# A change to a kernel

A Trainium2 kernel in raw Bass. Each change is traced through the code before it is run; then its result is given, and at the end why.

## The inputs

From the reference program:

~~~python
D_MODEL = 1024
BATCH = 1
SEQ = 512
DEPTH = 1
CHUNK = 64
Q_BLOCK = 128
D_CONV = D_MODEL // 2
CONV_WIDTH = 31
N_DIFF_HEADS = 4
DIFF_HEAD_DIM = 64
VALUE_HEAD_DIM = 2 * DIFF_HEAD_DIM
D_ATTN = N_DIFF_HEADS * VALUE_HEAD_DIM
D_IN = 2 * D_CONV + 3 * D_ATTN
REL_BUCKETS = 32
REL_MAX_DIST = 128
N_EXPERTS = 32
TOP_K = 4
D_FF = D_MODEL
SWIGLU_LIMIT = 7.0
SWIGLU_ALPHA = 1.702
MOE_BLOCK = 128
EPS = 1e-5
kernel_name = "hybrid_conv_diffattn_moe_block"
_drawn_inputs = setup_inputs
def setup_inputs(seed: int = 0) -> dict:
    key = jax.random.key(seed)
    ks = jax.random.split(key, 21)
    f32 = jnp.float32
    def nrm(k, shape, scale):
        return jax.random.normal(k, shape, f32) * scale
    return {
        "x": nrm(ks[0], (BATCH, SEQ, D_MODEL), 1.0),
        "norm_mix_g": 1.0 + nrm(ks[1], (DEPTH, D_MODEL), 0.02),
        "w_in": nrm(ks[2], (DEPTH, D_MODEL, D_IN), D_MODEL ** -0.5),
        "conv_w": nrm(ks[3], (DEPTH, CONV_WIDTH, D_CONV), CONV_WIDTH ** -0.5),
        "conv_b": nrm(ks[4], (DEPTH, D_CONV), 0.01),
        "conv_ln_g": 1.0 + nrm(ks[5], (DEPTH, D_CONV), 0.02),
        "conv_ln_b": nrm(ks[6], (DEPTH, D_CONV), 0.01),
        "q_norm_g": 1.0 + nrm(ks[7], (DEPTH, 2, DIFF_HEAD_DIM), 0.02),
        "k_norm_g": 1.0 + nrm(ks[8], (DEPTH, 2, DIFF_HEAD_DIM), 0.02),
        "lambda_qk": nrm(ks[9], (DEPTH, 4, DIFF_HEAD_DIM), 0.1),
        "subln_g": 1.0 + nrm(ks[10], (DEPTH, VALUE_HEAD_DIM), 0.02),
        "rel_bias": nrm(ks[11], (REL_BUCKETS, N_DIFF_HEADS), 0.5),
        "w_out": nrm(ks[12], (DEPTH, D_CONV + D_ATTN, D_MODEL), (D_CONV + D_ATTN) ** -0.5),
        "norm_ffn_g": 1.0 + nrm(ks[13], (DEPTH, D_MODEL), 0.02),
        "router_w": nrm(ks[14], (DEPTH, D_MODEL, N_EXPERTS), D_MODEL ** -0.5),
        "router_b": nrm(ks[15], (DEPTH, N_EXPERTS), 0.01),
        "w_gate_up": nrm(ks[16], (DEPTH, N_EXPERTS, D_MODEL, 2 * D_FF), D_MODEL ** -0.5),
        "b_gate_up": nrm(ks[17], (DEPTH, N_EXPERTS, 2 * D_FF), 0.01),
        "w_down": nrm(ks[18], (DEPTH, N_EXPERTS, D_FF, D_MODEL), D_FF ** -0.5),
        "b_down": nrm(ks[19], (DEPTH, N_EXPERTS, D_MODEL), 0.01),
    }
def setup_inputs(seed=0):
    import zlib
    import numpy as np
    out = dict(_drawn_inputs(seed))
    spreads = {}
    factors = {'conv_b': 3.393, 'conv_ln_b': 3.882, 'router_b': 3.047, 'b_gate_up': 8.0, 'b_down': 8.0}
    for name, (base, spread) in spreads.items():
        noise = np.random.default_rng([zlib.crc32(name.encode()), seed]).standard_normal(out[name].shape)
        drawn = base * np.exp(spread * noise) if base else spread * noise
        out[name] = __import__('jax').numpy.asarray(drawn.astype(out[name].dtype))
    for name, factor in factors.items():
        out[name] = (out[name] * factor).astype(out[name].dtype)
    return out
~~~

## The kernel

This version passes the check below. Parts that the changes do not touch are left out, as marked.

~~~python
import math
from contextlib import ExitStack
import concourse.bass as bass
from concourse import mybir
F32 = mybir.dt.float32
F32R = mybir.dt.float32r
I32 = mybir.dt.int32
U32 = mybir.dt.uint32
ALU = mybir.AluOpType
ACT = mybir.ActivationFunctionType
AX = mybir.AxisListType
P = 128
S, D = 512, 1024
T, KT = S // P, D // P
DC = 512
# ... lines 16 to 18 left out
E, TOPK, FF = 32, 4, 1024
# ... lines 20 to 30 left out
CW = 2048
RING, FRONT_RING, HI = 12, 6, 3
# ... lines 33 to 35 left out
UP, DOWN = 8, 4
# ... lines 37 to 53 left out
def build(nc, x, norm_mix_g, w_in, conv_w, conv_b, conv_ln_g, conv_ln_b, q_norm_g, k_norm_g,
# ... lines 55 to 57 left out
    with ctx:
        base = (nc.sbuf_base + 63) // 64 * 64
        def at(name, shape, dt, offset):
            return nc.alloc_sbuf_tensor_at(name, shape, dt, offset=base + offset)
        def sem(name):
            return ctx.enter_context(nc.semaphore(name))
# ... lines 64 to 66 left out
        c0 = (RING + HI) * CW * 4
        diag = at("diag", [P, PE_TAPS, P], F32, 4 * CW * 4)
        ident = at("ident", [P, P], F32, c0)
        tri = at("tri", [P, P], F32, c0 + 1024)
        inv_dc = at("inv_dc", [P, P], F32, c0 + 1536)
        ones = at("ones", [P, P], F32, c0 + 2048)
        tri_r = at("tri_r", [P, P], F32R, c0 + 512)
        ones_r = at("ones_r", [P, P], F32R, c0 + 1536)
# ... lines 75 to 86 left out
        eps, spare = vecs[:, 23:24], vecs[:, 29:30]
# ... lines 88 to 99 left out
        r0 = c0 + 7168
# ... lines 101 to 114 left out
        h1 = at("h1", [P, T, D], F32, r0)
# ... lines 116 to 131 left out
        qk_ss = at("qk_ss", [P, 2, 32], F32, c0 + 3072)
        qk_rstd = at("qk_rstd", [P, 2, 32], F32, c0 + 3328)
        att = at("att", [P, 2, 8], F32, c0 + 3584)
        inv_sum = at("inv_sum", [P, T * H], F32, c0 + 3648)
        hn = at("hn", [P, T, D], F32, r0 + 49152)
        hnT = at("hnT", [P, 2, KT * P], F32, r0 + 66048)
# ... lines 138 to 147 stand in the diff
        dest = at("dest", [P, T, TOPK], I32, k0 + 3456)
        payload = at("payload", [P, T, TOPK, 2], I32, k0 + 3520)
        idx8 = at("idx8", [P, 8], U32, k0 + 3776)
        top8 = at("top8", [P, T, 8], F32, k0 + 3808)
        f96 = at("f96", [P, 24], F32, k0 + 3936)
        slot0_i = at("slot0_i", [P, 4], I32, k0 + 4096)
# ... lines 154 to 156 left out
        pos = at("pos", [P, T, E], F32, r0 + 29696)
# ... lines 158 to 160 left out
        xg = at("xg", [P, D], F32, r0 + 16384)
# ... lines 162 to 164 left out
        aT_lo = at("aT_lo", [P, KT, P], F32R, r0 + 32768)
# ... lines 166 to 177 stand in the diff
        bias_rows = nc.dram_tensor("bias_rows", [H, P * REL], F32).ap()
        hn_rows = nc.dram_tensor("hn_rows", [S, D], F32).ap()
# ... lines 180 to 182 left out
        tab_loaded, gmix_loaded, small_loaded = sem("tab_loaded"), sem("gmix_loaded"), sem("small_loaded")
# ... lines 184 to 202 stand in the diff
        scores_done, max_ready, exp_done, pd_ready = (
# ... lines 204 to 211 left out
        out_done, h1_done, payload_made = sem("out_done"), sem("h1_done"), sem("payload_made")
        ss2_done, hn_ready, hnT_done, hnT_evac, logits_done = (
            sem("ss2_done"), sem("hn_ready"), sem("hnT_done"), sem("hnT_evac"), sem("logits_done"))
        top_ready, gate_exp, mask_ready, rank_done, pay_ready, rows_scattered = (
            sem("top_ready"), sem("gate_exp"), sem("mask_ready"), sem("rank_done"), sem("pay_ready"),
            sem("rows_scattered"))
        e96_ready, count_done, flag_ready, prefix_done, tables_ready, items_done, items_ready = (
            sem("e96_ready"), sem("count_done"), sem("flag_ready"), sem("prefix_done"), sem("tables_ready"),
            sem("items_done"), sem("items_ready"))
        bhl_hi, bhl_ready, bhl_moved, b_dn_loaded = sem("bhl_hi"), sem("bhl_ready"), sem("bhl_moved"), sem("b_dn_loaded")
# ... lines 222 to 228 left out
        lin_ready, sig_ready, act_ready = (
# ... lines 230 to 239 stand in the diff
        mask_copied = sem("mask_copied")
        out_stored = sem("out_stored")
# ... lines 242 to 253 left out
        MEAN, CENTRE, SQUARE, VARIANCE, DEVIATION, NORM, SILU, SPLIT, FIRST_TILE = 5, 5, 5, 6, 6, 7, 7, 8, 9
        TAPS_BESIDE = 5
# ... lines 256 to 261 stand in the diff
        FRONT_USES = [FRONT_SLOT.count(s) for s in range(RING)]
# ... lines 263 to 270 left out
        FIRST_HI = HI
# ... lines 272 to 274 left out
        def _(sp):
            for t in range(T):
                sp.dma_start(h1[:, t, :], x[t * P:(t + 1) * P, :]).then_inc(x_loaded[t], 16)
            for c in range(N_FRONT):
# ... lines 279 to 286 left out
                if c < 4:
                    first = (c % 2) * DC + (c // 2) * 256
# ... lines 289 to 295 left out
                sp.dma_start(ring[:, FRONT_SLOT[c], :].rearrange("p (k n) -> p k n", k=parts),
                             src.rearrange("(k p) n -> p k n", p=P)).then_inc(slot_loaded[FRONT_SLOT[c]], 16)
            def load_up(number, expert, k):
                sp.dma_start(ring[:, slot(number), :], w_gate_up[expert, k * P:(k + 1) * P, :]
                             ).then_inc(slot_loaded[slot(number)], 16)
            def load_down(number, expert, j):
# ... lines 302 to 307 stand in the diff
                    sp.wait_ge(hn_stored, 16 * T)
                if m == PER_ITEM - 2:
                    sp.wait_ge(bhl_ready, 2)
                if m == PER_ITEM - 1:
                    sp.wait_ge(bhl_moved, 16)
                if m >= PER_ITEM:
                    sp.wait_ge(chunk_used, chunk(0, m) - PER_ITEM + 1)
                elif m >= FRONT_RING:
                    last = max(c for c in range(N_FRONT) if FRONT_SLOT[c] == slot(m))
                    sp.wait_ge(chunk_used, last + 1)
# ... lines 318 to 321 left out
            sp.wait_ge(items_ready, 1)
# ... lines 323 to 344 left out
        def _(pool):
# ... lines 346 to 410 left out
            def gather(n, index):
# ... lines 412 to 417 left out
                pool.indirect_dma_start(
                    out=xg[:, :], out_offset=None, in_=hn_rows,
# ... lines 420 to 426 stand in the diff
                        in_=payload[:, t, j, :], in_offset=None, bounds_check=E * S - 1,
                        oob_is_err=False).then_inc(rows_scattered, 16)
            pool.wait_ge(logits_done, T)
            pool.wait_ge(bhl_ready, 2)
            pool.dma_start(b_hl[:, :], b_split[:, :]).then_inc(bhl_moved, 16)
# ... lines 432 to 438 left out
            pool.wait_ge(rows_scattered, 16 * T * TOPK)
# ... lines 440 to 448 left out
            def move_slots(b):
                steps = 4 * (b - 1)
                token, gate = slice(0, 1), slice(1, 2)
                COPY = nc.gpsimd.tensor_copy
                COPY(slots_moved[:, :, token], slots[:, 1:5, token]).then_inc(move_step, 1)
                COPY(slots_moved[:, :, gate].bitcast(F32), slots[:, 1:5, gate].bitcast(F32)).then_inc(move_step, 1)
                pool.wait_ge(move_step, steps + 2)
                pool.sem_inc(pool_passed, 1)
                COPY(slots[:, 0:4, token], slots_moved[:, :, token]).then_inc(move_step, 1)
                COPY(slots[:, 0:4, gate].bitcast(F32), slots_moved[:, :, gate].bitcast(F32)).then_inc(move_step, 1)
# ... lines 459 to 466 left out
            pool.wait_ge(first_slots[0], 16)
# ... lines 468 to 473 stand in the diff
            with pool.Fori(1, last) as b:
# ... lines 475 to 488 left out
        def _(act):
# ... lines 490 to 502 left out
            def hi_front(c):
                act.wait_ge(slot_loaded[FRONT_SLOT[c]], 16 * FRONT_SLOT[:c + 1].count(FRONT_SLOT[c]))
                if c >= HI:
                    act.wait_ge(chunk_used, c - HI + 1)
                nc.scalar.activation(whi[:, c % HI, :], ring[:, FRONT_SLOT[c], :], ACT.Copy).then_inc(hi_ready, 1)
# ... lines 508 to 578 left out
            qk_turned(1, 1)
# ... lines 580 to 585 stand in the diff
                act.wait_ge(max_ready, 2 * (i + 1))
# ... lines 587 to 590 left out
            def o_out(i):
# ... lines 592 to 594 left out
                act.wait_ge(inv_ready, i + 1)
                o = bank(VALUE_BANK + i % 2)[:, 0:DV]
                nc.scalar.activation(o_tok[:, qb, cols], o, ACT.Copy, scale=inv_sum[:, i:i + 1]).then_inc(o_evac, 1)
                nc.scalar.activation(o, o, ACT.Square, scale=inv_sum[:, i:i + 1],
                                     accum_out=so[:, i:i + 1]).then_inc(o_evac, 1)
            def square_centred():
                act.wait_ge(centred, 1)
                nc.scalar.activation(ln_tmp[:, :, :], acc[:, :, :], ACT.Square).then_inc(squared, 1)
            def deviation():
                act.wait_ge(var_done, 1)
                nc.scalar.activation(std[:, :], bank(SPARE_BANK), ACT.Sqrt, bias=eps).then_inc(std_done, 1)
            def silu():
# ... lines 607 to 609 left out
                                         scale=ln_g[:, c:c + 1]).then_inc(silu_done, 1)
# ... lines 611 to 617 stand in the diff
                if i == 0:
# ... lines 619 to 624 left out
                nc.scalar.activation(pdT[:, i % 2, 0:(qb + 1) * P], bank(TURN_BANK)[:, 0:(qb + 1) * P],
                                     ACT.Copy).then_inc(pdT_evac, 1)
# ... lines 627 to 630 left out
            if len(units) <= HI13:
                hi_front(13)
            o_out(len(units) - 1)
            act.wait_ge(o_evac, 2 * len(units))
            nc.scalar.activation(rstdo[:, :], so[:, :], ACT.Sqrt, bias=eps, scale=1.0 / DV).then_inc(o_std, 1)
# ... lines 636 to 649 stand in the diff
                act.wait_ge(act_step, T + t + 1)
                nc.scalar.activation(rstd2[:, t:t + 1], ss2[:, t:t + 1], ACT.Sqrt, bias=eps, scale=1.0 / D).then_inc(ss2_done, 1)
            def turned(t):
                act.wait_ge(hnT_done, t + 1)
                if t >= 2:
                    act.wait_ge(lgT_done, t - 1)
                nc.scalar.activation(hnT[:, t % 2, :], bank(0, 2), ACT.Copy).then_inc(hnT_evac, 1)
            def logits_out(t):
# ... lines 658 to 660 left out
                nc.scalar.activation(lgT[:, :], bank(LOGITS[t])[0:E, 0:P], ACT.Copy).then_inc(lgT_evac, 1)
# ... lines 662 to 664 left out
            def gates_exp(t):
                act.wait_ge(top_ready, t + 1)
                nc.scalar.activation(gates[:, t, 0:4], top8[:, t, 0:4], ACT.Exp, bias=gates[:, t, 4:5],
                                     accum_out=gates[:, t, 5:6]).then_inc(gate_exp, 1)
            def hi_item(body, number):
                act.wait_ge(slot_loaded[slot(number)], loads(body, number))
# ... lines 671 to 687 stand in the diff
            logits_out(2)
# ... lines 689 to 695 stand in the diff
            gates_exp(2)
            hi_item(0, 2)
            gates_exp(3)
            def xgT_out(n):
                for half in range(2):
                    act.wait_ge(xgT_done, 2 * n + half + 1)
                    nc.scalar.activation(xT_hi[:, half * 4:half * 4 + 4, :], bank(6 + half), ACT.Copy).then_inc(xgT_hi, 1)
# ... lines 703 to 715 left out
            def y_out(n, used, place=0):
# ... lines 717 to 719 left out
                nc.scalar.activation(y_sb[:, :], bank(4, 2), ACT.Copy,
                                     scale=slots[:, place, 1:2].bitcast(F32)).then_inc(y_ready, 1)
            def body(b, first=False):
# ... lines 723 to 729 left out
                for j in range(2):
                    hi_item(b, 2 * UP + j)
                sigmoid(b + 1)
                hi_item(b, 2 * UP + 2)
                xgT_out(b + 2)
                hi_item(b, 2 * UP + 3)
# ... lines 736 to 753 stand in the diff
# ... lines 754 to 765 left out
        def _(dve):
            steps = 0
            def link(ins):
                nonlocal steps
                steps += 1
                ins.then_inc(dve_step, 1)
                dve.wait_ge(dve_step, steps)
            TT = nc.vector.tensor_tensor
            TS = nc.vector.tensor_scalar
            STT = nc.vector.scalar_tensor_tensor
            COPY = nc.vector.tensor_copy
# ... lines 777 to 785 left out
            def lo_front(c):
                dve.wait_ge(hi_ready, c + 1)
                TT(wlo[:, FRONT_SLOT[c], :], ring[:, FRONT_SLOT[c], :], whi[:, c % HI, :].bitcast(F32),
                   ALU.subtract).then_inc(lo_ready, 1)
# ... lines 790 to 913 left out
            def centre():
                dve.wait_ge(mean_done, 1)
                TT(acc[:, :, :], acc[:, :, :], bank(SPARE_BANK).unsqueeze(1).to_broadcast([P, 4, S]), ALU.subtract).then_inc(centred, 1)
            def norm():
# ... lines 918 to 921 left out
            def conv_lo():
                dve.wait_ge(conv_hi, 1)
                TT(uT_lo[:, 0:4, :], ln_tmp[:, :, :], uT_hi[:, 0:4, :].bitcast(F32), ALU.subtract).then_inc(mix_conv, 1)
            def add_tile(j):
# ... lines 926 to 931 left out
                TT(h1[:, t, cols], bank(CONV_BANK[j]), h1[:, t, cols], ALU.add).then_inc(h1_conv, 1)
            def conv_end():
                conv(DVE_TAPS)
                add_pe_taps()
            def lam():
                dve.wait_ge(lam_exp, 1)
                link(TT(rlam[:, 1:2], lam2[:, 1:2], lam2[:, 0:1], ALU.subtract))
# ... lines 939 to 945 stand in the diff
                if i + 1 < len(units):
                    row_max(i + 1)
                if i > FIRST_TILE:
                    add_tile(i - FIRST_TILE - 1)
# ... lines 950 to 963 left out
            for t in range(T):
                cols = slice(t * P, (t + 1) * P)
                dve.wait_ge(oT_hi, t + 1)
                STT(out=uT_lo[:, 4:8, cols], in0=bank(t).rearrange("p (h c) -> p h c", h=H), scalar=sg,
                    in1=uT_hi[:, 4:8, cols].bitcast(F32), op0=ALU.mult, op1=ALU.subtract).then_inc(mix_attn, 1)
            lo_front(13)
            add_tile(2 * T - 1)
            def add_rest(t):
                if t < T - 1:
                    dve.wait_ge(out_done, t + 1)
                else:
                    dve.wait_ge(chunk_used, N_FRONT)
                if t == 0:
                    dve.wait_ge(h1_conv, 2 * T)
                TT(h1[:, t, :], bank(4 + 2 * (t % 2), 2), h1[:, t, :], ALU.add).then_inc(h1_done, 1)
            def normalise(t):
# ... lines 980 to 982 left out
# ... lines 983 to 992 stand in the diff
                link(nc.vector.max(out=top8[:, t, :], in_=lg[:, t, :]))
                TS(gates[:, t, 4:5], top8[:, t, 0:1], -1.0, None, ALU.mult).then_inc(top_ready, 1)
                link(nc.vector.max_index(out=idx8[:, :], in_max=top8[:, t, :], in_values=lg[:, t, :]))
                link(COPY(gates[:, t, 8:12], idx8[:, 0:4]))
                link(TT(ones_of, iota_e[:, :].unsqueeze(1).to_broadcast([P, TOPK, E]),
                        gates[:, t, 8:12].unsqueeze(2).to_broadcast([P, TOPK, E]), ALU.is_equal))
                link(nc.vector.tensor_reduce(out=mask[:, t, 0, :], in_=ones_of.rearrange("p j e -> p e j"),
                                             axis=AX.X, op=ALU.add))
                COPY(mask_r[:, t, :], mask[:, t, 0, :]).then_inc(mask_ready, 1)
                COPY(mask[:, t, 1:3, :], mask[:, t, 0:1, :].to_broadcast([P, 2, E])).then_inc(mask_copied, 1)
            def position(t):
                dve.wait_ge(rank_done, t + 1)
                if t == 0:
                    dve.wait_ge(e96_ready, 2)
                link(TT(pos[:, t, :], bank(RANKS[t])[:, 0:E], row_e[:, :], ALU.add))
                TS(sel_rows[:, t, :], place_no[:, 0, :], pos[:, t, 0:1], mask[:, t, 0, 0:1], ALU.is_equal,
                   ALU.mult).then_inc(rows_chosen, 1)
            def next_lists():
                for t in range(T):
# ... lines 1012 to 1035 stand in the diff
                   ALU.subtract).then_inc(lo_ready, 1)
            def split_xgT(n):
                for half in range(2):
# ... lines 1039 to 1069 stand in the diff
            lo_item(0, 1)
# ... lines 1071 to 1073 left out
            TS(slot0_i[:, 1:AHEAD], bank(4)[:, 497:496 + AHEAD], float(NOWHERE), None, ALU.add).then_inc(slot0_ready, 1)
# ... lines 1075 to 1079 left out
            def places():
                dve.wait_ge(prefix_done, 1)
                link(COPY(f96[0:96, 1:2], bank(4)[0:96, 128:129]))
                TS(f96[0:96, 4:20], iota_e[0:96, 0:16], f96[0:96, 1:2], f96[0:96, 0:1], ALU.is_equal,
                   ALU.mult).then_inc(tables_ready, 1)
                COPY(item_e[:, 0:E], iota_e[:, :]).then_inc(tables_ready, 1)
            def items():
                dve.wait_ge(items_done, 1)
                COPY(item_e[:, E:ITEMS], bank(5)[:, 128:144]).then_inc(tables_ready, 1)
                COPY(item_row_i[0:1, 0:E], row_e[0:1, :]).then_inc(tables_ready, 1)
                COPY(item_row_i[0:1, E:ITEMS], bank(5)[0:1, 160:176]).then_inc(tables_ready, 1)
                nc.vector.memset(item_row_i[0:1, ITEMS:PLACES], 0).then_inc(tables_ready, 1)
                for i in range(2):
                    TS(last_item_i[0:1, i:i + 1], bank(5)[0:1, 208:209], float(E - 1 - i), None, ALU.add).then_inc(tables_ready, 1)
                dve.wait_ge(flag_ready, 1)
                dve.wait_ge(tables_ready, 8)
                COPY(item_e_i[0:1, :], item_e[0:1, :]).then_inc(items_ready, 1)
# ... lines 1097 to 1118 left out
            def act_out(n):
# ... lines 1120 to 1123 left out
                STT(out=act_sb[:, :], in0=sig[:, :], scalar=SILU_LIMIT, in1=lin[:, :], op0=ALU.min,
                    op1=ALU.mult).then_inc(act_ready, 1)
            def body(b, first=False):
                if not first:
                    lo_item(b, UP + 0)
                if not first:
# ... lines 1130 to 1132 left out
                lo_item(b, UP + 3)
# ... lines 1134 to 1139 stand in the diff
                clip(b + 1)
                lo_item(b, 2 * UP + 2)
                split_xgT(b + 2)
                lo_item(b, 2 * UP + 3)
# ... lines 1144 to 1166 stand in the diff
            last = dve.value_load(last_item_i[0:1, 0:1], min_val=E - 1, max_val=ITEMS - 1)
# ... lines 1168 to 1176 left out
        def _(pe):
            MM = nc.tensor.matmul
# ... lines 1179 to 1198 left out
            for c in range(4):
# ... lines 1200 to 1205 left out
                for o in range(2):
                    if c == 1 and o == 1:
                        pe.wait_ge(brow_evac, 1)
                    for k in range(KT):
# ... lines 1210 to 1212 left out
                        ins = split_mm(bank(2 * c + o), W_hi[:, wc], W_lo[:, wc], uT_hi[:, k, :], uT_lo[:, k, :],
                                       first=(k == 0), last=(k == KT - 1))
# ... lines 1215 to 1224 left out
            for c in range(4, 10):
# ... lines 1226 to 1235 left out
                for o in range(4):
                    for kk in range(4):
                        k, cols = 4 * kh + kk, slice(o * P, (o + 1) * P)
                        wk = slice(kk * 512, (kk + 1) * 512)
                        ins = split_mm(bank(first_bank + o), uT_hi[:, k, cols], uT_lo[:, k, cols], W_hi[:, wk], W_lo[:, wk],
                                       first=(c % 2 == 0 and kk == 0), last=(c % 2 == 1 and kk == 3))
# ... lines 1242 to 1284 left out
            def half_rows(o, c, t, done):
                n, kh = W_OUT[c - 10]
                W_hi, W_lo = whi[:, c % HI, :], wlo[:, FRONT_SLOT[c], :]
                for kk in range(4):
                    k, cols, wk = 4 * kh + kk, slice(t * P, (t + 1) * P), slice(kk * 512, (kk + 1) * 512)
                    ins = split_mm(o, uT_hi[:, k, cols], uT_lo[:, k, cols], W_hi[:, wk], W_lo[:, wk],
                                   first=(kk == 0), last=(kk == 3))
# ... lines 1292 to 1304 left out
            beside = {MEAN: means, VARIANCE: variance}
# ... lines 1306 to 1347 left out
            def out_rows(t):
                pe.wait_ge(mix_attn, t + 1)
                if t == 1:
                    pe.wait_ge(h1_conv, 2 * T)
                if t >= 2:
                    pe.wait_ge(h1_done, t - 1)
                o = 4 + 2 * (t % 2)
                half_rows(bank(o), 12, t, chunk_used if t == T - 1 else None)
                if t == 0:
                    pe.wait_ge(lo_ready, N_FRONT)
                half_rows(bank(o + 1), 13, t, chunk_used if t == T - 1 else out_done)
# ... lines 1359 to 1373 left out
            def turn_lg(t):
                pe.wait_ge(lgT_evac, t + 1)
                nc.tensor.transpose(bank(LOGITS[t])[:, P:P + E], lgT[:, :], ident[0:E, 0:E]).then_inc(logits_done, 1)
            def ranks(t):
                if t == 0:
                    pe.wait_ge(mix_attn, T)
                if t == 1:
                    pe.wait_ge(rows_chosen, 1)
                for s in range(t):
                    pe.wait_ge(mask_ready, s + 1)
                    MM(bank(RANKS[t])[:, 0:E], ones_r[:, :], mask_r[:, s, :], start=(s == 0), stop=False)
                pe.wait_ge(mask_ready, t + 1)
                MM(bank(RANKS[t])[:, 0:E], tri_r[:, :], mask_r[:, t, :], start=(t == 0), stop=True).then_inc(rank_done, 1)
# ... lines 1387 to 1393 left out
            def first_rows(t):
                pe.wait_ge(rows_chosen, t + 1)
                pe.wait_ge(hn_ready, t + 1)
                if t == 0:
                    pe.wait_ge(h1_done, T)
                for half in range(2):
                    for k in range(4):
                        d = (half * 4 + k) * P
                        ins = MM(bank(6 + half)[:, k * P:(k + 1) * P], hn[:, t, d:d + P], sel_rows[:, t, :],
                                 start=(t == 0 and k == 0), stop=(t == T - 1 and k == 3))
                    if t == T - 1:
                        ins.then_inc(xgT_done, 1)
            out_rows(0)
            out_rows(1)
            turn_h1(0)
# ... lines 1409 to 1431 stand in the diff
                pe.wait_ge(slot0_ready, 1)
                for t in range(T):
                    ins = MM(bank(4)[0:96, 128:129], mask[:, t, :, :].rearrange("p r e -> p (r e)"), ones[:, 0:1],
                             start=(t == 0), stop=(t == T - 1))
                ins.then_inc(count_done, 1)
            def prefix():
                pe.wait_ge(flag_ready, 1)
                MM(bank(4)[0:96, 128:129], tri[0:96, 0:96], f96[0:96, 0:1], start=True, stop=True).then_inc(prefix_done, 1)
            def item_table():
                pe.wait_ge(tables_ready, 2)
                pe.wait_ge(e96_ready, 8)
                MM(bank(5)[:, 128:145], e96[:, :], f96[0:96, 4:21], start=True, stop=True)
# ... lines 1444 to 1452 stand in the diff
                if isinstance(n, int) and n < 2:
# ... lines 1454 to 1470 left out
            def use_up(body, number, k):
                pe.wait_ge(lo_ready, chunk(body, number) + 1)
                W_hi, W_lo = whi[:, hi_of(number), :], wlo[:, slot(number), :]
                for o in range(4):
                    cols = slice(o * 512, (o + 1) * 512)
                    ins = split_mm(bank(o), xT_hi[:, k, :], xT_lo[:, k, :], W_hi[:, cols], W_lo[:, cols],
                                   first=(k == 0), last=False)
                ins.then_inc(chunk_used, 1)
            def bias_up(n):
                pe.wait_ge(sel_up_ready, n + 1)
                for o in range(4):
                    rows = slice(2 * E * (o % 2), 2 * E * (o % 2 + 1))
# ... lines 1483 to 1493 stand in the diff
                W_hi, W_lo = whi[:, hi_of(number), :], wlo[:, slot(number), :]
                for kk in range(2):
                    k = 2 * j + kk
                    for o in range(2):
                        cols = slice(kk * D + o * 512, kk * D + (o + 1) * 512)
                        ins = split_mm(bank(4 + o), aT_hi[:, k, :], aT_lo[:, k, :], W_hi[:, cols], W_lo[:, cols],
                                       first=(k == 0), last=(k == KT - 1))
                ins.then_inc(chunk_used, 1)
            def body(b, first=False):
                for k in range(UP):
                    if k == 0:
                        pe.wait_ge(lin_ready, b + 1)
# ... lines 1506 to 1514 stand in the diff
                    use_down(b, 2 * UP + j, j)
            pe.wait_ge(xgT_ready, 2)
            for k in range(UP):
# ... lines 1518 to 1521 left out
                if k == 2:
# ... lines 1523 to 1540 stand in the diff
            last = pe.value_load(last_item_i[0:1, 0:1], min_val=E - 1, max_val=ITEMS - 1)
# ... lines 1542 to 1569 left out
~~~

## The check

Each version is built for the chip and then run in the instruction-level simulator with its race detector on. The run must end, and the outputs must be finite and agree with the reference within bounds. A version can fail by a data race, a semaphore race, a deadlock, NaN or inf, wrong values, a read of memory that it has not written, or a refusal by the build. The simulator fills memory that was never written with NaN and refuses most reads of bytes that still belong to an earlier tile.

## Change 1, to the kernel above

~~~diff
--- before.py
+++ after.py
@@ -138,10 +138,9 @@
         g_ffn = at("g_ffn", [P, D], F32, r0 + 74240)
         k0 = r0 + 78336
         lg = at("lg", [P, T, E], F32, k0)
-        onehj = at("onehj", [P, 2, TOPK, E], F32, c0 + 3072)
+        onehj = at("onehj", [P, T, TOPK, E], F32, r0 + 36864)
         lgT = at("lgT", [E, P], F32, r0 + 65536)
-        onehj_late = at("onehj_late", [P, 2, TOPK, E], F32, r0 + 74240)
-        prod = at("prod", [P, TOPK, E], F32, k0 + 1024)
+        prod = at("prod", [P, T, TOPK, E], F32, r0 + 38912)
         mask = at("mask", [P, T, 3, E], F32, k0 + 1536)
         mask_r = at("mask_r", [P, T, E], F32R, c0 + 5504)
         gates = at("gates", [P, T, 16], F32, k0 + 3200)
@@ -166,12 +165,13 @@
         lin = at("lin", [P, FF], F32, r0 + 40960)
         sig = at("sig", [P, FF], F32, r0 + 45056)
         b_raw = at("b_raw", [P, 2 * FF], F32, 4 * CW * 4)
-        b_dn = at("b_dn", [E, D], F32, r0 + 32768)
+        b_dn = at("b_dn", [3 * E, D], F32, r0 + 40960)
+        b_dhl = at("b_dhl", [3 * E, D], F32R, r0 + 32768)
         act_sb = at("act_sb", [P, FF], F32, r0 + 49152)
         y_sb = at("y_sb", [P, D], F32, r0 + 53248)
         b_hl = at("b_hl", [P, 2 * FF], F32R, r0 + 66048)
         b_split = at("b_split", [P, 2 * FF], F32R, 5 * CW * 4)
-        gateT = at("gateT", [E, T, P], F32, r0 + 57856)
+        gate_hl = at("gate_hl", [3 * E, T, P], F32R, r0 + 57856)
         psum = ctx.enter_context(nc.psum_tensor("psum", [P, 8 * 512], F32))
         def bank(i, n=1):
             return psum[:, i * 512:(i + n) * 512]
@@ -184,19 +184,18 @@
         g_ffn_loaded, braw_loaded = sem("g_ffn_loaded"), sem("braw_loaded")
         bias_stored, bias_loaded = sem("bias_stored"), sem("bias_loaded")
         table_filled, hn_stored = sem("table_filled"), sem("hn_stored")
-        consts, cast_step, dve_step, act_step = sem("consts"), sem("cast_step"), sem("dve_step"), sem("act_step")
+        consts, dve_step, act_step = sem("consts"), sem("dve_step"), sem("act_step")
         eps_set, xs_done, xT_done, uhi_done, u_ready = (
             sem("eps_set"), sem("xs_done"), sem("xT_done"), sem("uhi_done"), sem("u_ready"))
-        tab_ready, brow_done, brow_evac, bias_masked, bhi_done, bias_split = (
-            sem("tab_ready"), sem("brow_done"), sem("brow_evac"), sem("bias_masked"), sem("bhi_done"),
-            sem("bias_split"))
+        tab_ready, brow_done, brow_evac, bias_masked,  = (
+            sem("tab_ready"), sem("brow_done"), sem("brow_evac"), sem("bias_masked"), )
         lam_sum, lam_exp = sem("lam_sum"), sem("lam_exp")
         hi_ready, lo_ready, chunk_used = sem("hi_ready"), sem("lo_ready"), sem("chunk_used")
         g_sig, conv_in, conv_dve = sem("g_sig"), sem("conv_in"), sem("conv_dve")
         cw_turned, cw_ready = sem("cw_turned"), sem("cw_ready")
         diag_ready, conv_pe, conv_sum = sem("diag_ready"), sem("conv_pe"), sem("conv_sum")
-        table_set, rstd1_root, rstd1_ready, qg_scaled, inv_ready = (
-            sem("table_set"), sem("rstd1_root"), sem("rstd1_ready"), sem("qg_scaled"), sem("inv_ready"))
+        table_set, rstd1_root, qg_scaled, inv_ready = (
+            sem("table_set"), sem("rstd1_root"), sem("qg_scaled"), sem("inv_ready"))
         qk_tile, qk_squared, v_evac, qk_std, qk_scaled = (
             sem("qk_tile"), sem("qk_squared"), sem("v_evac"), sem("qk_std"), sem("qk_scaled"))
         qkT_done, qkT_hi, qkT_ready = sem("qkT_done"), sem("qkT_hi"), sem("qkT_ready")
@@ -230,10 +229,11 @@
             sem("lin_ready"), sem("sig_ready"), sem("act_ready"))
         aT_done, aT_hi_done, aT_ready, y_ready = (
             sem("aT_done"), sem("aT_hi_done"), sem("aT_ready"), sem("y_ready"))
-        gd_ready, gdT_done, gdT_evac, bias_dn_done, bias_dn_added, bhl_one = (
-            sem("gd_ready"), sem("gdT_done"), sem("gdT_evac"), sem("bias_dn_done"), sem("bias_dn_added"),
+        gd_ready, gdT_done, bias_dn_done, bias_dn_added, bhl_one = (
+            sem("gd_ready"), sem("gdT_done"), sem("bias_dn_done"), sem("bias_dn_added"),
             sem("bhl_one"))
         pool_passed = sem("pool_passed")
+        bdn_hi, bdn_ready, gate_hi, gate_ready = sem("bdn_hi"), sem("bdn_ready"), sem("gate_hi"), sem("gate_ready")
         lgT_done, lgT_evac = sem("lgT_done"), sem("lgT_evac")
         rw_scaled = sem("rw_scaled")
         rows_chosen = sem("rows_chosen")
@@ -256,6 +256,7 @@
         CONV_BANK = [SPARE_BANK] * (2 * T - 1) + [7]
         PE_TAPS_BESIDE = (6, 7, 7, 7, 4)
         HI13 = FIRST_TILE + T
+        BIAS = FIRST_TILE + 1
         LOGITS, RANKS = (2, 4, 5, 0), (3, 3, 2, 5)
         units = [(qb, h) for qb in range(T) for h in range(H)]
         FRONT_SLOT = [0, 1, 2, 3, 4, 5, 0, 1, 2, 3, 0, 1, 2, 3]
@@ -302,6 +303,9 @@
                 src = w_down[expert, j * 2 * P:(j + 1) * 2 * P, :].rearrange("(k p) n -> p k n", p=P)
                 sp.dma_start(ring[:, slot(number), :].rearrange("p (k n) -> p k n", k=2),
                              src).then_inc(slot_loaded[slot(number)], 16)
+            sp.wait_ge(conv_sum, 1)
+            for part in range(4):
+                sp.dma_start(b_raw[part * E:(part + 1) * E, :], b_gate_up).then_inc(braw_loaded, 16)
             sp.wait_ge(pv_done, len(units))
             for m in range(2 * UP + DOWN):
                 if m == PER_ITEM - 3:
@@ -420,7 +424,7 @@
                     in_offset=bass.IndirectOffsetOnAxis(ap=index, axis=0), bounds_check=last_token,
                     oob_is_err=False).then_inc(xg_loaded, 16)
             def scatter_rows(t):
-                pool.wait_ge(pay_ready, t + 1)
+                pool.wait_ge(pay_ready, 1)
                 for j in range(TOPK):
                     pool.indirect_dma_start(
                         out=slot_table, out_offset=bass.IndirectOffsetOnAxis(ap=dest[:, t, j:j + 1], axis=0),
@@ -468,6 +472,9 @@
             pool.sem_inc(gates_ready, 1)
             for n in range(1, 4):
                 pool.wait_ge(first_slots[n], 16)
+            for t in range(T):
+                pool.wait_ge(bias_dn_added, t + 1)
+                pool.dma_start(out[t * P:(t + 1) * P, :], h1[:, t, :]).then_inc(out_stored, 16)
             pool.wait_ge(out_stored, 16 * T)
             pool.wait_ge(items_ready, 1)
             last = pool.value_load(last_item_i[0:1, 0:1], min_val=E - 1, max_val=ITEMS - 1)
@@ -580,6 +587,9 @@
             act.wait_ge(lam_sum, 1)
             nc.scalar.activation(lam2[:, :], lam2[:, :], ACT.Exp).then_inc(lam_exp, 1)
             qk_turned(1, 2)
+            def bias_high():
+                act.wait_ge(bhl_one, 1)
+                nc.scalar.activation(b_split[:, :], b_raw[:, :], ACT.Copy).then_inc(bhl_hi, 1)
             def exps(i):
                 qb, h = units[i]
                 nk = (qb + 1) * P
@@ -611,7 +621,7 @@
                 act.wait_ge(silu_done, 4)
                 nc.scalar.activation(uT_hi[:, 0:4, :], ln_tmp[:, :, :], ACT.Copy).then_inc(conv_hi, 1)
             beside = {1: lambda: hi_front(12),
-                      SQUARE: square_centred, DEVIATION: deviation, SILU: silu, HI13: lambda: hi_front(13)}
+                      SQUARE: square_centred, DEVIATION: deviation, SILU: silu, HI13: lambda: hi_front(13), BIAS + 1: bias_high}
             exps(0)
             for i in range(len(units)):
                 qb, h = units[i]
@@ -636,14 +646,10 @@
             act.wait_ge(mix_conv, 1)
             act.wait_ge(pd_ready, len(units))
             act.dma_start(g_ffn[:, :], norm_ffn_g.partition_broadcast(P)).then_inc(g_ffn_loaded, 16)
-            for part in range(4):
-                act.dma_start(b_raw[part * E:(part + 1) * E, :], b_gate_up).then_inc(braw_loaded, 16)
             for t in range(T):
                 act.wait_ge(oT_done, t + 1)
                 nc.scalar.activation(uT_hi[:, 4:8, t * P:(t + 1) * P], bank(t).rearrange("p (h c) -> p h c", h=H),
                                      ACT.Copy, scale=sg).then_inc(oT_hi, 1)
-            act.wait_ge(bhl_one, 1)
-            nc.scalar.activation(b_split[:, :], b_raw[:, :], ACT.Copy).then_inc(bhl_hi, 1)
             def root(t):
                 act.wait_ge(h1_done, t + 1)
                 nc.scalar.activation(hn[:, t, :], h1[:, t, :], ACT.Square, accum_out=ss2[:, t:t + 1]).then_inc(act_step, 1)
@@ -671,17 +677,15 @@
                 act.wait_ge(chunk_used, chunk(body, number) - HI + 1)
                 nc.scalar.activation(whi[:, hi_of(number), :], ring[:, slot(number), :], ACT.Copy).then_inc(hi_ready, 1)
             root(0)
+            turned(0)
             root(1)
-            turned(0)
             store(0)
+            turned(1)
             root(2)
             logits_out(0)
-            turned(1)
-            gates_exp(0)
-            nc.scalar.activation(spare, eps, ACT.Sqrt)
             store(1)
+            turned(2)
             root(3)
-            turned(2)
             logits_out(1)
             turned(3)
             store(2)
@@ -689,7 +693,9 @@
             store(3)
             logits_out(3)
             act.wait_ge(chunk_used, N_FRONT)
-            act.dma_start(b_dn[:, :], b_down).then_inc(b_dn_loaded, 16)
+            for part in range(3):
+                act.dma_start(b_dn[part * E:(part + 1) * E, :], b_down).then_inc(b_dn_loaded, 16)
+            gates_exp(0)
             gates_exp(1)
             hi_item(0, 0)
             hi_item(0, 1)
@@ -736,18 +742,18 @@
             xgT_out(0)
             hi_item(0, FIRST_HI)
             hi_item(0, FIRST_HI + 1)
-            for k in range(FIRST_HI + 2, UP):
+            for k in range(FIRST_HI + 2, UP - 1):
                 hi_item(0, k)
+            act.wait_ge(b_dn_loaded, 48)
+            nc.scalar.activation(b_dhl[:, :], b_dn[:, :], ACT.Copy).then_inc(bdn_hi, 1)
+            hi_item(0, UP - 1)
+            hi_item(0, UP + 0)
             act.wait_ge(gdT_done, 1)
             act.wait_ge(hn_stored, 16 * T)
-            nc.scalar.activation(gateT[:, :, :], bank(4)[0:E, :].rearrange("p (t c) -> p t c", t=T),
-                                 ACT.Copy).then_inc(gdT_evac, 1)
-            hi_item(0, UP + 0)
+            nc.scalar.activation(gate_hl[:, :, :], bank(4)[0:3 * E, :].rearrange("p (t c) -> p t c", t=T),
+                                 ACT.Copy).then_inc(gate_hi, 1)
             hi_item(0, UP + 1)
             sigmoid(0)
-            for t in range(T):
-                act.wait_ge(bias_dn_added, t + 1)
-                act.dma_start(out[t * P:(t + 1) * P, :], h1[:, t, :]).then_inc(out_stored, 16)
             xgT_out(1)
             body(0, first=True)
             act.wait_ge(items_ready, 1)
@@ -939,7 +945,15 @@
                 link(TS(rlam[:, 1:2], rlam[:, 1:2], LAMBDA_INIT, None, ALU.subtract))
                 qk_lo(1, 2)
                 qk_lo(1, 3)
-            beside = {MEAN - 1: conv_end, CENTRE: centre, NORM: norm, SPLIT: conv_lo, SPLIT + 1: lambda: lo_front(12)}
+            def one_more():
+                dve.wait_ge(braw_loaded, 64)
+                linear = b_raw[:, :].rearrange("p (f two) -> p two f", two=2)[:, 1, :]
+                TS(linear, linear, 1.0, None, ALU.add).then_inc(bhl_one, 1)
+            def bias_low(low):
+                dve.wait_ge(bhl_hi, 1)
+                TT(b_split[low, :], b_raw[low, :], b_split[low, :].bitcast(F32), ALU.subtract).then_inc(bhl_ready, 1)
+            beside = {BIAS: one_more, BIAS + 2: lambda: bias_low(slice(E, 2 * E)), BIAS + 3: lambda: bias_low(slice(3 * E, P)),
+                      MEAN - 1: conv_end, CENTRE: centre, NORM: norm, SPLIT: conv_lo, SPLIT + 1: lambda: lo_front(12)}
             row_max(0)
             lam()
             for i in range(len(units)):
@@ -983,10 +997,8 @@
                 link(nc.vector.reciprocal(rstd2[:, t:t + 1], rstd2[:, t:t + 1]))
                 STT(out=hn[:, t, :], in0=h1[:, t, :], scalar=rstd2[:, t:t + 1], in1=g_ffn[:, :],
                     op0=ALU.mult, op1=ALU.mult).then_inc(hn_ready, 1)
-            def chosen(t):
-                return onehj[:, t] if t < 2 else onehj_late[:, t - 2]
             def choose(t):
-                ones_of = chosen(t)
+                ones_of = onehj[:, t]
                 dve.wait_ge(logits_done, t + 1)
                 link(STT(out=lg[:, t, :], in0=bank(LOGITS[t])[:, P:P + E], scalar=rstd2[:, t:t + 1], in1=rb[:, :],
                          op0=ALU.mult, op1=ALU.add))
@@ -1012,24 +1024,34 @@
                     for e in range(1, AHEAD):
                         TS(sel0[:, t, e - 1, :], place_no[:, e, :], pos[:, t, e:e + 1], mask[:, t, 0, e:e + 1], ALU.is_equal,
                            ALU.mult).then_inc(sel0_ready, 1)
-            def place(t):
-                link(TT(prod[:, :, :], chosen(t), pos[:, t, :].unsqueeze(1).to_broadcast([P, TOPK, E]), ALU.mult))
-                link(nc.vector.tensor_reduce(out=gates[:, t, 12:16], in_=prod[:, :, :], axis=AX.X, op=ALU.add))
-                link(COPY(dest[:, t, :], gates[:, t, 12:16]))
-                dve.wait_ge(gate_exp, t + 1)
-                link(nc.vector.reciprocal(gates[:, t, 6:7], gates[:, t, 5:6]))
-                if t == 0:
-                    dve.wait_ge(payload_made, 1)
-                TS(payload[:, t, :, 1].bitcast(F32), gates[:, t, 0:4], gates[:, t, 6:7], None, ALU.mult).then_inc(pay_ready, 1)
-            def dense_gates(t):
-                dve.wait_ge(pay_ready, t + 1)
-                link(TT(prod[:, :, :], chosen(t),
-                        payload[:, t, :, 1].bitcast(F32).unsqueeze(2).to_broadcast([P, TOPK, E]), ALU.mult))
-                nc.vector.tensor_reduce(out=lg[:, t, :], in_=prod[:, :, :].rearrange("p j e -> p e j"),
-                                        axis=AX.X, op=ALU.add).then_inc(gd_ready, 1)
-                dve.wait_ge(gd_ready, t + 1)
-            COPY(tri_r[:, :], tri[:, :])
-            COPY(ones_r[:, :], ones[:, :])
+            def place():
+                link(TT(prod[:, :, :, :], onehj[:, :, :, :], pos[:, :, :].unsqueeze(2).to_broadcast([P, T, TOPK, E]), ALU.mult))
+                link(nc.vector.tensor_reduce(out=gates[:, :, 12:16], in_=prod[:, :, :, :], axis=AX.X, op=ALU.add))
+                link(COPY(dest[:, :, :], gates[:, :, 12:16]))
+                dve.wait_ge(gate_exp, T)
+                link(nc.vector.reciprocal(gates[:, :, 6:7], gates[:, :, 5:6]))
+                dve.wait_ge(payload_made, 1)
+                TT(payload[:, :, :, 1].bitcast(F32), gates[:, :, 0:4], gates[:, :, 6:7].to_broadcast([P, T, TOPK]),
+                   ALU.mult).then_inc(pay_ready, 1)
+            def dense_gates():
+                dve.wait_ge(pay_ready, 1)
+                link(TT(prod[:, :, :, :], onehj[:, :, :, :],
+                        payload[:, :, :, 1].bitcast(F32).unsqueeze(3).to_broadcast([P, T, TOPK, E]), ALU.mult))
+                link(nc.vector.tensor_reduce(out=mask[:, :, 0, :], in_=prod[:, :, :, :].rearrange("p t j e -> p t e j"),
+                                             axis=AX.X, op=ALU.add))
+                COPY(mask[:, :, 1:3, :], mask[:, :, 0:1, :].to_broadcast([P, T, 2, E])).then_inc(gd_ready, 1)
+            def down_bias_low():
+                dve.wait_ge(bdn_hi, 1)
+                low = slice(2 * E, 3 * E)
+                TT(b_dhl[low, :], b_dn[low, :], b_dhl[low, :].bitcast(F32), ALU.subtract).then_inc(bdn_ready, 1)
+            def gate_low():
+                dve.wait_ge(gate_hi, 1)
+                low = slice(E, 2 * E)
+                TT(gate_hl[low, :, :], bank(4)[low, :].rearrange("p (t c) -> p t c", t=T),
+                   gate_hl[low, :, :].bitcast(F32), ALU.subtract).then_inc(gate_ready, 1)
+            def add_down_bias(t):
+                dve.wait_ge(bias_dn_done, t + 1)
+                TT(h1[:, t, :], bank(4, 2), h1[:, t, :], ALU.add).then_inc(bias_dn_added, 1)
             def lo_item(body, number):
                 dve.wait_ge(hi_ready, chunk(body, number) + 1)
                 TT(wlo[:, slot(number), :], ring[:, slot(number), :], whi[:, hi_of(number), :].bitcast(F32),
@@ -1039,31 +1061,21 @@
                     dve.wait_ge(xgT_hi, 2 * n + half + 1)
                     TT(xT_lo[:, half * 4:half * 4 + 4, :], bank(6 + half).rearrange("p (k c) -> p k c", k=4),
                        xT_hi[:, half * 4:half * 4 + 4, :].bitcast(F32), ALU.subtract).then_inc(xgT_ready, 1)
-            def one_more():
-                dve.wait_ge(braw_loaded, 64)
-                linear = b_raw[:, :].rearrange("p (f two) -> p two f", two=2)[:, 1, :]
-                TS(linear, linear, 1.0, None, ALU.add).then_inc(bhl_one, 1)
-            def bias_low(low):
-                dve.wait_ge(bhl_hi, 1)
-                TT(b_split[low, :], b_raw[low, :], b_split[low, :].bitcast(F32), ALU.subtract).then_inc(bhl_ready, 1)
-            one_more()
             add_rest(0)
             normalise(0)
-            bias_low(slice(E, 2 * E))
             add_rest(1)
             normalise(1)
-            bias_low(slice(3 * E, P))
             add_rest(2)
             normalise(2)
+            add_rest(3)
             choose(0)
-            add_rest(3)
             normalise(3)
             position(0)
             choose(1)
+            position(1)
             choose(2)
-            position(1)
+            position(2)
             choose(3)
-            position(2)
             position(3)
             lo_item(0, 0)
             split_xgT(0)
@@ -1134,6 +1146,8 @@
                 pick(b + 1, sel_up, sel_up_ready, up_done)
                 for k in range(4, UP):
                     lo_item(b, UP + k)
+                    if first:
+                        add_down_bias(k - 4)
                 split_aT(b)
                 lo_item(b, 2 * UP + 0)
                 lo_item(b, 2 * UP + 1)
@@ -1144,23 +1158,18 @@
             lo_item(0, 3)
             flags()
             lo_item(0, 4)
-            place(0)
-            place(1)
+            place()
             places()
             lo_item(0, 5)
-            place(2)
-            place(3)
+            items()
+            dense_gates()
             lo_item(0, 6)
-            items()
-            for t in range(T):
-                dense_gates(t)
             pick(0, sel_up, sel_up_ready, None)
+            down_bias_low()
             lo_item(0, 7)
             lo_item(0, UP + 0)
+            gate_low()
             clip(0)
-            for t in range(T):
-                dve.wait_ge(bias_dn_done, t + 1)
-                TT(h1[:, t, :], bank(4 + 2 * (t % 2), 2), h1[:, t, :], ALU.add).then_inc(bias_dn_added, 1)
             split_xgT(1)
             lo_item(0, UP + 1)
             body(0, first=True)
@@ -1409,23 +1418,23 @@
             out_rows(2)
             logits(0)
             turn_h1(1)
+            out_rows(3)
             turn_lg(0)
-            out_rows(3)
-            ranks(0)
             turn_h1(2)
             logits(1)
             turn_h1(3)
             turn_lg(1)
+            ranks(0)
             logits(2)
             logits(3)
             turn_lg(2)
+            first_rows(0)
+            turn_lg(3)
             ranks(1)
-            turn_lg(3)
-            first_rows(0)
+            first_rows(1)
             ranks(2)
-            first_rows(1)
+            first_rows(2)
             ranks(3)
-            first_rows(2)
             first_rows(3)
             def counts():
                 pe.wait_ge(mask_copied, T)
@@ -1444,9 +1453,10 @@
                 MM(bank(5)[:, 160:177], r96[:, :], f96[0:96, 4:21], start=True, stop=True)
                 MM(bank(5)[:, 192:209], ones[0:96, :], f96[0:96, 4:21], start=True, stop=True).then_inc(items_done, 1)
             def turn_gates():
-                pe.wait_ge(gd_ready, T)
+                pe.wait_ge(gd_ready, 1)
                 for t in range(T):
-                    ins = nc.tensor.transpose(bank(4)[0:E, t * P:(t + 1) * P], lg[:, t, :], ident[:, :])
+                    ins = nc.tensor.transpose(bank(4)[0:3 * E, t * P:(t + 1) * P], mask[:, t, :, :].rearrange("p r e -> p (r e)"),
+                                              ident[:, :])
                 ins.then_inc(gdT_done, 1)
             def transpose_xg(n):
                 pe.wait_ge(xg_loaded, n * 16)
@@ -1483,11 +1493,14 @@
                     ins = MM(bank(o), sel_up[rows, :], b_hl[rows, o * 512:(o + 1) * 512], start=False, stop=True)
                 ins.then_inc(up_done, 1)
             def bias_down(t):
-                o = 4 + 2 * (t % 2)
-                if t >= 2:
-                    pe.wait_ge(bias_dn_added, t - 1)
+                if t == 0:
+                    pe.wait_ge(bdn_ready, 1)
+                    pe.wait_ge(gate_ready, 1)
+                    pe.wait_ge(items_ready, 1)
+                else:
+                    pe.wait_ge(bias_dn_added, t)
                 for n in range(2):
-                    ins = MM(bank(o + n), gateT[:, t, :], b_dn[:, n * 512:(n + 1) * 512], start=True, stop=True)
+                    ins = MM(bank(4 + n), gate_hl[:, t, :], b_dhl[:, n * 512:(n + 1) * 512], start=True, stop=True)
                 ins.then_inc(bias_dn_done, 1)
             def use_down(body, number, j):
                 pe.wait_ge(lo_ready, chunk(body, number) + 1)
@@ -1506,9 +1519,13 @@
                     if k == 6:
                         transpose_act(b)
                     use_up(b, UP + k, k)
+                    if first and 3 <= k < 3 + T:
+                        bias_down(k - 3)
                 bias_up(b + 1)
                 transpose_xg(b + 2)
                 pe.wait_ge(aT_ready, 2 * (b + 1))
+                if first:
+                    pe.wait_ge(bias_dn_added, T)
                 if not first:
                     pe.wait_ge(y_ready, b)
                 for j in range(DOWN):
@@ -1523,18 +1540,13 @@
                     counts()
                 if k == 3:
                     prefix()
-                if k == 5:
+                if k == 4:
                     item_table()
                 if k == 6:
                     turn_gates()
             pe.wait_ge(bhl_moved, 16)
             bias_up(0)
             pe.wait_ge(items_ready, 1)
-            pe.wait_ge(gdT_evac, 1)
-            pe.wait_ge(b_dn_loaded, 16)
-            for t in range(T):
-                bias_down(t)
-            pe.wait_ge(bias_dn_added, T)
             transpose_xg(1)
             pe.wait_ge(xgT_ready, 4)
             body(0, first=True)
~~~

### Trace

1. The hunks in order.
 - Layout: `onehj` becomes [P,T,TOPK,E] at r0+36864, `prod` is widened to r0+38912, and `onehj_late` is gone.
 - `b_dn` becomes 96 rows at r0+40960. `b_dhl` (F32R) is at r0+32768, and `gate_hl` replaces `gateT` at r0+57856.
 - Semaphores: `cast_step`, `gdT_evac` and others are dropped; `bdn_hi`, `bdn_ready`, `gate_hi` and `gate_ready` are added.
 - SP loads `b_raw` after `conv_sum`. Pool waits for `pay_ready` 1 and stores `out`.
 - ACT: `bias_high` moves beside unit 11; roots and turns are reordered; `b_dn` is loaded three times; `b_dhl` and `gate_hl` are cast.
 - DVE: the bias split moves beside units 10, 12 and 13; `place` and `dense_gates` are batched; two `COPY` lines into `tri_r` and `ones_r` are removed; the choose/position order changes; `add_down_bias` goes into the first body.
 - PE: router order, `item_table` at k=4, a 96-row gate transpose, and `bias_down` inside the first body.

2. Space. `onehj` takes 4·4·32·4 = 2048 bytes, 36864 to 38912; `prod` runs 38912 to 40960, where `b_dn` begins and ends at 45056. `aT_lo` ends at 36864, so `onehj` and `prod` do not meet it. `b_dn` shares bytes with `lin`, `b_dhl` with `aT_lo`, and `gate_hl` with `hn` tile 2. The old front tensors there are partly unprinted, but `choose(0)` now follows `add_rest(3)`, which waits for `chunk_used >= N_FRONT`, so all output-projection reads are over.

3. Does the early bias split deadlock? SP has issued the front chunks before `wait_ge(conv_sum, 1)`. DVE `one_more` (i=10) waits for `braw_loaded` 64 = 4·16; ACT `bias_high` (i=11) waits for `bhl_one`; DVE's low parts (12, 13) wait for `bhl_hi`. The order is increasing, and the keys 4, 5, 7, 8, 9, 10, 12, 13 and 1, 5, 6, 7, 11, 13 are distinct. The increment of `conv_sum` is in left-out lines. `bhl_ready` still reaches 2. No cycle appears.

4. Router order. PE: `out_rows(3)`, then `turn_lg(0)`, which needs `lgT_evac` 1. ACT reaches `logits_out(0)` after `root(2)`, which needs `h1_done` 3; DVE gives that from `add_rest(2)` after `normalise(1)`. `ranks(0)` needs `mask_ready` 1 from `choose(0)`, which needs `logits_done` 1. Middle: `first_rows(0)` needs `rows_chosen` 1 from `position(0)`, which needs `rank_done` 1, already issued. Last: `ranks(3)` needs `choose(3)` and `logits_done` 4; `turn_lg(3)` stands ahead. This closes without a cycle.

5. Batched gates. `pay_ready` is incremented once, and Pool and DVE wait for 1. `gate_exp` reaches T on ACT before the first items. `tables_ready` totals 2+1+1+1+1+2 = 8, as waited for. `item_table` at k=4 needs `tables_ready` 2 from `places`, placed after `lo_item(0,4)`; PE gets there with chunks 0 to 4. `items()` needs `items_done`, then `dense_gates` gives `gd_ready` before k=6.

6. Is the down bias arithmetic right? Gate rows 0-31 are high, 32-63 low, 64-95 high; `b_dhl` rows are high, high, low. The sum is hi·hi + lo·hi + hi·lo, as wanted. The low slices begin at partitions 32 and 64 on both inputs, so the start quadrants agree.

7. Banks 4 and 5 in the first body. `bias_down(0)` waits for `bdn_ready`, `gate_ready` and `items_ready`, so readers of both banks are done. For t=1..3 it waits for `bias_dn_added` t. DVE adds after `lo_item(b, UP+4..7)`, PE after `use_up` k=3..6: each needs only what precedes it. `use_down` waits for `bias_dn_added` T. `split_aT` follows `add_down_bias(3)`, which waited for `bias_dn_done` 4, so `b_dhl` has been read before `aT_lo` is written. `clip(0)` follows `down_bias_low` by way of `lo_item(0, 7)`'s `lo_ready`, PE's `up_done` and ACT's `sig_ready`, so `b_dn` is dead before `lin`. The bank of `transpose_act` is in left-out lines.

8. Pool now stores `out` after `bias_dn_added`, then waits for 16·T; body 0 on PE and DVE gives the four increments before it needs anything printed after that wait. This closes.

9. Who now writes the F32R constants? The removed lines were `COPY(tri_r[:, :], tri[:, :])` and `COPY(ones_r[:, :], ones[:, :])`. No `+` line writes either name. Yet the unchanged `ranks` still issues `MM(bank(RANKS[t])[:, 0:E], tri_r[:, :], mask_r[:, t, :], ...)`, and for s < t with `ones_r`. Could the same bytes be filled under another name? `tri_r` is c0+512 to c0+1024; `ident` ends at c0+512 (128·4 bytes) and `tri` begins at c0+1024, so no printed tensor covers it. `ones_r` is c0+1536 to c0+2048, exactly `inv_dc`, which would hold the averaging constant rather than ones.

10. The first trip: `ranks(0)` passes `mix_attn` and `mask_ready` 1, and takes `tri_r` as the stationary operand. With no writer among the printed lines, those 512 bytes per partition were never written, so the simulator holds NaN there. A matmul sums over partitions, so bank 3 columns 0 to 31 would be NaN, then `pos` and `dest`. On a chip, `ranks(1)` would further weight earlier tiles by `inv_dc`'s values. No wait can mend an absent write. A writer in left-out lines cannot be excluded, but the removed pair is the only one printed, and the `inv_dc` overlap means such a `COPY` must come after the layer norm.

11. Weighing: the new pipelining closes wherever the lines are printed. The removed constant casts are met on every schedule, at `ranks(0)`, before the expert items. The forecast is that the never-written `tri_r` bytes are read; the same event could instead be reported as NaN on the way, and wrong ranks from `ones_r` would come only after it.

Verdict before the run: it reads memory that it has not written, or goes out of bounds (chance of passing: 12 in 100).

### Result

The version read memory that it had not written, or went out of bounds.

~~~text
RuntimeError: Attempt to read data for sbuf tensor tri_r_57 (id: 14) accessed memory that's uninitialized
~~~

## Trying a fix

Steps 9 and 10 found this: tri_r in the message is the stationary operand of ranks(0), left without its COPY. The suffix 57 and id 14 only identify the tensor. ones_r lost its COPY too, so both removed lines must return, before choose(0).

~~~diff
--- before.py
+++ after.py
@@ -1053,4 +1053,6 @@
                 dve.wait_ge(bias_dn_done, t + 1)
                 TT(h1[:, t, :], bank(4, 2), h1[:, t, :], ALU.add).then_inc(bias_dn_added, 1)
+            COPY(tri_r[:, :], tri[:, :])
+            COPY(ones_r[:, :], ones[:, :])
             def lo_item(body, number):
                 dve.wait_ge(hi_ready, chunk(body, number) + 1)
~~~

Both casts run on the vector engine before add_rest(0), hence before every mask_ready increment that ranks awaits, as in the passing version. The layer norm has then finished with inv_dc, whose bytes ones_r takes. No count or space total changes. The remaining risk is a second fault hidden behind ranks(0), in the batched gates, the unprinted tenants of reused bytes, or the bank of transpose_act; the printed waits close, so passing is likelier than not. Chance of passing: 77 in 100.

The patched version passed the check.

The run confirms that the two restored casts cure the fault. They bring back writers and give up nothing of the change's reordering or batching; the version was not run on a chip. No run tested either `COPY` alone, so the need for `ones_r` rests on the code. "must return, before choose(0)" is too strict for `ones_r`: its first printed reader, the first matmul of `ranks(1)`, comes after the wait for `rows_chosen` 1, which `position(0)` gives, so by the code a `COPY` between `choose(0)` and `position(0)` would be covered too.

## Why change 1 failed

The rule that decides the case is the check's own: a read of memory that the version has not written is a failure. That the reading instruction was the matmul of `ranks(0)` is likely, since the message names only the tensor. Before the change the two `COPY` lines stood on DVE ahead of `add_rest(0)`, and the `mask_ready` wait in `ranks` covered them without a semaphore of their own.

A chip would be harmed too, by the code (not run): `tri_r` would hold leftover bytes, and `ones_r` whatever `inv_dc` left there, so ranks, `pos` and `dest` would be wrong.

The trace in hindsight. Step 9 decided it, by asking who writes `tri_r` and adding up the neighbouring offsets. Step 5 has a false statement: "`gate_exp` reaches T on ACT before the first items". `hi_item(0, 0)`, `hi_item(0, 1)` and `hi_item(0, 2)` all precede `gates_exp(3)`; the wait in `place()` is still met, because `gates_exp(3)` needs nothing from `place()`. Step 10's NaN in bank 3 was not reached, since the read itself was refused. Step 3 rested on the left-out `conv_sum` increment and did not test `b_raw` against `diag`, which starts at the same offset; step 5's chunk count at k=4 and step 7's `transpose_act` bank also rested on left-out lines. The patched version keeps all these and passes, so the check found no fault there.

To carry over. When a change to a kernel drops lines that write a tile, search for the remaining readers of that tile, and check by offsets whether anything else writes those bytes before they are read, and with which values.
